# A change to a kernel

A Trainium2 kernel in raw Bass. Each change is traced through the code before it is run; then its result is given, and at the end why.

## The inputs

From the reference program:

~~~python
D_MODEL = 1024
BATCH = 1
SEQ = 512
DEPTH = 1
DEC_BATCH = 1
DEC_SEQ = 64
PAST_LEN = 512
CHUNK = 64
MIX_WIDTH = D_MODEL
R_WIDTH = MIX_WIDTH // 2
R_HEAD = 64
R_HEADS = R_WIDTH // R_HEAD
DECAY_LORA = 64
AAA_LORA = 64
GATE_LORA = 128
R_PROJ = 3 * R_WIDTH + DECAY_LORA + AAA_LORA + GATE_LORA
R_GN_EPS = R_HEAD * 1e-5
M_WIDTH = MIX_WIDTH - R_WIDTH
M_HEADDIM = 64
M_HEADS = M_WIDTH // M_HEADDIM
M_GROUPS = 2
M_STATE = 64
CONV_W = 4
CONV_DIM = M_WIDTH + 2 * M_GROUPS * M_STATE
M_PROJ = M_WIDTH + CONV_DIM + M_HEADS
IN_PROJ = R_PROJ + M_PROJ
N_KEYS = 128
N_EXPERTS = N_KEYS * N_KEYS
P_HEADS = 8
P_QDIM = 256
P_TOPK = 16
PEER_BLOCK = 256
NORM_EPS = 1e-6
kernel_name = 'hymba_rwkv7_mamba2_peer_stream_step'
~~~

The reference program's inputs, by name, type and shape:

~~~text
x_prompt: float32 [1, 512, 1024]
x_sample: float32 [1, 64, 1024]
state_rwkv_shift: float32 [1, 1, 1792]
state_rwkv_wkv: float32 [1, 1, 8, 64, 64]
state_mamba_conv: float32 [1, 1, 3, 768]
state_mamba_ssm: float32 [1, 1, 8, 64, 64]
norm1_w: float32 [1, 1024]
w_in: float32 [1, 1024, 3080]
rwkv_mu: float32 [1, 1792]
rwkv_w0: float32 [1, 512]
rwkv_w2: float32 [1, 64, 512]
rwkv_a0: float32 [1, 512]
rwkv_a2: float32 [1, 64, 512]
rwkv_g2: float32 [1, 128, 512]
rwkv_k_k: float32 [1, 512]
rwkv_k_a: float32 [1, 512]
rwkv_r_k: float32 [1, 8, 64]
rwkv_ln_w: float32 [1, 512]
rwkv_ln_b: float32 [1, 512]
mamba_conv_w: float32 [1, 4, 768]
mamba_conv_b: float32 [1, 768]
mamba_dt_bias: float32 [1, 8]
mamba_A_log: float32 [1, 8]
mamba_D: float32 [1, 8]
mamba_norm_w: float32 [1, 512]
w_out: float32 [1, 1024, 1024]
norm2_w: float32 [1, 1024]
peer_w_q: float32 [1, 1024, 2048]
peer_sub_keys: float32 [1, 2, 128, 128]
peer_u: float32 [1, 16384, 1024]
peer_v: float32 [1, 16384, 1024]
final_norm_w: float32 [1024]
~~~

## The kernel

This version passes the check below. Parts that the changes do not touch are left out, as marked.

~~~python
from collections import namedtuple
from contextlib import ExitStack
import numpy as np
import concourse.bass as bass
from concourse import mybir
F32 = mybir.dt.float32
F32R = mybir.dt.float32r
U32 = mybir.dt.uint32
ALU = mybir.AluOpType
ACT = mybir.ActivationFunctionType
AX_X = mybir.AxisListType.X
P = 128
# ... lines 13 to 15 left out
TOK = SEQ + DEC_SEQ
HALF = TOK // 2
DT = D_MODEL // P
# ... lines 19 to 46 left out
TB = 32
G_STEPS = TOK // (2 * TB)
AHEAD5 = 2 * G_STEPS
AHEAD4 = 38
NH = NG - (AHEAD4 + AHEAD5) // JJ
KEY4, KEY5 = NH * JJ, NH * JJ + AHEAD4
FETCH = 256
C_ID, C_ONE, C_TRI, C_REV, C_DINC, C_DEXC = (P * n for n in range(6))
C_MS = P * 6
C_MSB, C_IDB, C_LTB, C_LEV = (P * 7 + HALF_T * n for n in range(4))
C_DCOL = C_LEV + HALF_T * LEVELS
C_N = C_DCOL + 2
def shape_constants():
    c = np.zeros((P, C_N), np.float32)
    s = np.arange(P)[:, None]
    t = np.arange(P)[None, :]
    c[:, C_ID:C_ID + P] = s == t
    c[:, C_ONE:C_ONE + P] = 1
    c[:, C_TRI:C_TRI + P] = s <= t
    c[:, C_REV:C_REV + P] = s > t
    mid = (s <= HD - 1)
    c[:, C_DINC:C_DINC + P] = DECAY_SCALE * ((s <= t).astype(np.float32) - mid)
    c[:, C_DEXC:C_DEXC + P] = DECAY_SCALE * ((s < t).astype(np.float32) - mid)
    c[:, C_MS:C_MS + P] = s < t
    s, t = s % HALF_T, np.arange(HALF_T)[None, :]
    c[:, C_MSB:C_MSB + HALF_T] = s < t
    c[:, C_IDB:C_IDB + HALF_T] = s == t
    for n in range(LEVELS):
        b = 1 << n
        low = (s // (2 * b) == t // (2 * b)) & (s // b > t // b)
        c[:, C_LEV + HALF_T * n:C_LEV + HALF_T * (n + 1)] = (low | (s == t)) if n else low
        if n == 0:
            high = (s // 2 == t // 2) & (t > s)
            c[:, C_LTB:C_LTB + HALF_T] = high
    c[:, C_DCOL] = DECAY_SCALE * mid[:, 0]
    c[:, C_DCOL + 1] = DECAY_SCALE * (~mid[:, 0])
    return c
def bc(ap, axis, shape):
    return ap.unsqueeze(axis).broadcast_to(shape)
def three_products(pe, out, ah, al, bh, bl, first, last):
    pe.matmul(out, ah, bh, start=first, stop=False)
    pe.matmul(out, ah, bl, start=False, stop=False)
    return pe.matmul(out, al, bh, start=False, stop=last)
class Acts:
    def __init__(self, core, ctx, name, x=None):
        self.x = core.sb(name + "_x", [P, DT, TOK], ctx=ctx) if x is None else x
        self.hi = core.sb(name + "_hi", [P, DT, TOK], F32R, ctx=ctx)
        self.lo = core.sb(name + "_lo", [P, DT, TOK], F32R, ctx=ctx)
class Core:
    def __init__(self, nc, ctx, a):
        self.nc, self.ctx, self.a = nc, ctx, a
        self.psum = ctx.enter_context(nc.psum_tensor("banks", [P, 8, 512], F32))
        self.ident = self.sb("ident", [P, P])
# ... lines 100 to 106 stand in the diff
    def sem(self, name):
        return self.ctx.enter_context(self.nc.semaphore(name))
    def bank(self, n):
        return self.psum[:, n % 8, :]
class Chain:
    def __init__(self, sem):
        self.sem, self.n = sem, 0
    def on(self, eng):
        self.eng = eng
        return self
    def __call__(self, ins):
        ins.then_inc(self.sem, 1)
        self.n += 1
        self.eng.wait_ge(self.sem, self.n)
class Gemm:
    def __init__(self, core, ctx, name, acts, count, dram, banks=(0, 1, 2, 3)):
        self.acts = acts
        self.core, self.count, self.dram, self.banks = core, count, dram, banks
        self.raw = core.sb(name + "_raw", [P, 3, DT * P], ctx=ctx)
        self.wh = core.sb(name + "_wh", [P, 2, DT * P], F32R, ctx=ctx)
        self.wl = core.sb(name + "_wl", [P, 2, DT * P], F32R, ctx=ctx)
        self.loaded = [core.sem(f"{name}_loaded{n}") for n in range(3)]
        self.high = core.sem(name + "_high")
        self.low = core.sem(name + "_low")
        self.done = core.sem(name + "_done")
        self.taken = core.sem(name + "_taken")
    def load(self, sp, c):
        if c >= 3:
            sp.wait_ge(self.low, c - 2)
        sp.dma_start(self.raw[:, c % 3, :], self.dram[c]).then_inc(self.loaded[c % 3], 16)
    def split_high(self, act, c):
        act.wait_ge(self.loaded[c % 3], 16 * (c // 3 + 1))
        if c >= 2:
            act.wait_ge(self.done, c - 1)
        act.activation(self.wh[:, c % 2, :], self.raw[:, c % 3, :], ACT.Copy).then_inc(self.high, 1)
    def split_low(self, pool, c):
        pool.wait_ge(self.high, c + 1)
        pool.tensor_tensor(self.wl[:, c % 2, :], self.raw[:, c % 3, :],
                           self.wh[:, c % 2, :].bitcast(F32), ALU.subtract).then_inc(self.low, 1)
    def multiply(self, pe, c, ready=None):
        pe.wait_ge(self.low, c + 1)
        if c >= 2:
            pe.wait_ge(self.taken, c - 1)
        halves, dts = range(2), range(DT)
        order = [(half, dt) for half in halves for dt in dts] if ready is None else [
            (half, dt) for dt in dts for half in halves]
        for half, dt in order:
            if ready is not None and half == 0:
                pe.wait_ge(ready[0], ready[1] + dt + 1)
            cols, w = slice(half * HALF, (half + 1) * HALF), slice(dt * P, (dt + 1) * P)
            ins = three_products(pe, self.out(c, half), self.wh[:, c % 2, w], self.wl[:, c % 2, w],
                                 self.acts.hi[:, dt, cols], self.acts.lo[:, dt, cols], dt == 0, dt == DT - 1)
        ins.then_inc(self.done, 1)
    def out(self, c, half):
        return self.core.psum[:, self.banks[2 * (c % 2) + half], 0:HALF]
class Norm:
    def __init__(self, core, ctx, name, acts, which, halves, bank, sq=None):
        self.acts = acts
        self.core, self.which, self.halves, self.b = core, which, halves, bank
        self.sq = core.sb(name + "_sq", [P, 2, TOK], ctx=ctx) if sq is None else sq
        self.ctx, self.name = ctx, name
# ... lines 168 to 175 stand in the diff
        self.root = core.sb(name + "_root", [P, TOK], ctx=ctx)
        self.inv = core.sb(name + "_inv", [P, TOK], ctx=ctx)
        self.y = core.sb(name + "_y", [P, self.ny, TOK], ctx=ctx)
    def act_squares(self, act, ready=None):
        for dt in range(DT):
# ... lines 181 to 196 stand in the diff
    def act_high(self, act):
        for dt in range(DT):
# ... lines 199 to 205 stand in the diff
                              1.0 / D_MODEL, NORM_EPS, ALU.mult, ALU.add).then_inc(self.meaned, 1)
        dve.wait_ge(self.rooted, self.which + 1)
        dve.reciprocal(self.inv[:, :], self.root[:, :]).then_inc(self.scaled, 1)
        dve.wait_ge(self.scaled, self.b9 + 1)
        for dt in range(DT + 1):
            if dt < DT:
                if dt >= self.ny:
                    dve.wait_ge(self.low, self.b8 + dt - 1)
                dve.scalar_tensor_tensor(out=self.y[:, dt % self.ny, :], in0=self.acts.x[:, dt, :],
                                         scalar=self.core.norms[:, self.which, dt:dt + 1],
                                         in1=self.inv[:, :], op0=ALU.mult, op1=ALU.mult).then_inc(self.scaled, 1)
            if self.halves and dt:
                dve.wait_ge(self.high, self.b8 + dt)
                dve.tensor_tensor(self.acts.lo[:, dt - 1, :], self.y[:, (dt - 1) % 2, :],
                                  self.acts.hi[:, dt - 1, :].bitcast(F32), ALU.subtract).then_inc(self.low, 1)
class MixParams:
    def __init__(self, core, ctx):
        self.cst = core.sb("shape_constants", [P, C_N], ctx=ctx)
        self.rows = core.sb("param_rows", [P, 8, R_WIDTH], ctx=ctx)
        self.heads_row = core.sb("mamba_D", [P, HEADS], ctx=ctx)
        self.w2 = core.sb("w2", [P, R_WIDTH], ctx=ctx)
        self.g2 = core.sb("g2", [P, R_WIDTH], ctx=ctx)
        self.loaded = core.sem("mix_params_in")
    def load(self, sp, a):
        for dst, src in ((self.cst[:, :], a["consts"]), (self.rows[:, :, :], a["rows"]),
                         (self.heads_row[:, :], a["mamba_D"]), (self.w2[:, :], a["w2"]), (self.g2[:, :], a["g2"])):
            sp.dma_start(dst, src).then_inc(self.loaded, 16)
def project_in(core, following):
    nc, a = core.nc, core.a
    with ExitStack() as ctx:
        acts = Acts(core, ctx, "in")
        norm = Norm(core, ctx, "n1", acts, 0, True, 4)
        gemm = Gemm(core, ctx, "in", acts, NCT, a["w_in"])
        out = core.sb("row_out", [P, 3, XWIN], ctx=ctx)
        pr = core.sb("pr", [P, 2, RWIN + 1], ctx=ctx)
        px = core.sb("px", [P, 2, XWIN + CONV_W - 1], ctx=ctx)
        tmp = core.sb("tmp1", [P, 2, XWIN], ctx=ctx)
        par = core.sb("par1", [P, 3 * RT + XT_ * (CONV_W + 1 + CONV_W - 1)], ctx=ctx)
        mu, shift_in, = par[:, 0:RT], par[:, RT:2 * RT]
        cw = par[:, 3 * RT:3 * RT + XT_ * CONV_W].rearrange("p (x k) -> p x k", k=CONV_W)
        cb = par[:, 3 * RT + XT_ * CONV_W:3 * RT + XT_ * (CONV_W + 1)]
        cst = par[:, 3 * RT + XT_ * (CONV_W + 1):].rearrange("p (x k) -> p x k", k=CONV_W - 1)
        shift_out = core.sb("shift_out", [P, RT, 2], ctx=ctx)
        conv_out = core.sb("conv_out", [P, XT_, 2, CONV_W - 1], ctx=ctx)
        dtp = core.sb("dtp", [8, 4], ctx=ctx)
        dts = core.sb("dts", [8, 3, TOK], ctx=ctx)
        dto = core.sb("dt_out", [8, 2, TOK], ctx=ctx)
        x_in = [core.sem(f"x_in{n}") for n in range(4)]
        ones_in, norms_in = core.sem("ones_in"), core.sem("norms_in")
        par_in = core.sem("par_in")
        zeroed = core.sem("pads_zeroed")
        mixed = core.sem("row_mixed")
# ... lines 258 to 264 left out
        with nc.Block() as block:
            @block.sync
            def _(sp):
                for n in range(4):
                    sp.dma_start(acts.x[:, 2 * n:2 * n + 2, :], a["x"][:, 2 * n:2 * n + 2]).then_inc(x_in[n], 16)
# ... lines 270 to 277 left out
                for c in range(NCT - 1):
# ... lines 279 to 288 left out
                    else:
                        sp.wait_ge(gemm.taken, c + 1)
# ... lines 291 to 308 left out
            def _(pe):
                pe.wait_ge(ones_in, 16)
                norm.pe_sums(pe)
                for c in range(NCT):
                    gemm.multiply(pe, c, ready=(norm.low, norm.b8) if c == 0 else None)
            @block.scalar
            def _(act):
                link = core.chains["act"].on(act)
                norm.act_squares(act, ready=lambda dt: (x_in[dt // 2], 16))
                norm.act_root(act)
                gemm.split_high(act, 0)
                gemm.split_high(act, 1)
                norm.act_high(act)
                act.wait_ge(par_in, 48)
                act.wait_ge(zeroed, 2)
                def row_free(c):
                    if c >= 3:
                        act.wait_ge(sent[c % 3], 16 * (c // 3))
                link(act.activation(dtp[:, 2:3], dtp[:, 1:2], ACT.Exp))
                def silu(x):
                    act.wait_ge(conved, x + 1)
                    row_free(RT + x)
                    act.activation(out[:, (RT + x) % 3, :], tmp[:, 1, :], ACT.Silu, bias=cb[:, x:x + 1]).then_inc(silued, 1)
                for c in range(NCT):
                    act.wait_ge(gemm.done, c + 1)
                    a0, a1 = gemm.out(c, 0), gemm.out(c, 1)
                    n1 = SEQ - HALF
                    if c < RT:
                        if c >= 2:
                            act.wait_ge(mixed, c - 1)
                        row = pr[:, c % 2, :]
                        act.activation(row[:, SEQ + 1:SEQ + 2], shift_in[:, c:c + 1], ACT.Copy)
                        act.activation(row[:, 1:1 + HALF], a0, ACT.Copy)
                        act.activation(row[:, 1 + HALF:1 + SEQ], a1[:, 0:n1], ACT.Copy)
                        act.activation(row[:, SEQ + 2:], a1[:, n1:], ACT.Copy).then_inc(gemm.taken, 1)
                    elif c < RT + XT_:
                        x = c - RT
                        if x >= 2:
                            act.wait_ge(mixed, c - 1)
                        row = px[:, x % 2, :]
                        g = CONV_W - 1
                        act.activation(row[:, g + SEQ:g + SEQ + g], cst[:, x, :], ACT.Copy)
                        act.activation(row[:, g:g + HALF], a0, ACT.Copy)
                        act.activation(row[:, g + HALF:g + SEQ], a1[:, 0:n1], ACT.Copy)
                        act.activation(row[:, g + SEQ + g:], a1[:, n1:], ACT.Copy).then_inc(gemm.taken, 1)
                        if x >= 1:
                            silu(x - 1)
                    elif c < RT + XT_ + ZT:
                        if c == RT + XT_:
                            silu(XT_ - 1)
                        row_free(c)
                        act.activation(out[:, c % 3, 0:HALF], a0, ACT.Silu)
                        act.activation(out[:, c % 3, HALF:TOK], a1, ACT.Silu).then_inc(gemm.taken, 1)
                    else:
                        act.activation(dts[:, 0, 0:HALF], a0[0:8, :], ACT.Identity, bias=dtp[:, 0:1]).then_inc(dtc, 1)
                        act.activation(dts[:, 0, HALF:], a1[0:8, :], ACT.Identity, bias=dtp[:, 0:1]).then_inc(gemm.taken, 1)
                        act.wait_ge(gemm.taken, NCT)
                        link(act.activation(dts[:, 1, :], dts[:, 0, :], ACT.Abs))
                        link(act.activation(dts[:, 2, :], dts[:, 1, :], ACT.Exp, scale=-1.0))
                        act.activation(dts[:, 1, :], dts[:, 2, :], ACT.Ln, bias=1.0).then_inc(dtc, 1)
                    if c + 2 < NCT:
                        gemm.split_high(act, c + 2)
            @block.vector
# ... lines 372 to 377 stand in the diff
                for c in range(RT):
                    dve.wait_ge(gemm.taken, c + 1)
                    row = pr[:, c % 2, :]
                    link(dve.tensor_tensor(tmp[:, 0, 0:RWIN], row[:, 0:RWIN], row[:, 1:], ALU.subtract))
                    dve.tensor_copy(shift_out[:, c, :], row[:, SEQ:SEQ + 2 + DEC_SEQ:DEC_SEQ + 1]).then_inc(tails, 1)
                    if c >= 3:
                        dve.wait_ge(sent[c % 3], 16 * (c // 3))
                    dve.scalar_tensor_tensor(out=out[:, c % 3, 0:RWIN], in0=tmp[:, 0, 0:RWIN], scalar=mu[:, c:c + 1],
                                             in1=row[:, 1:], op0=ALU.mult, op1=ALU.add).then_inc(mixed, 1)
                    dve.wait_ge(mixed, c + 1)
                for x in range(XT_):
                    c = RT + x
                    dve.wait_ge(gemm.taken, c + 1)
                    row = px[:, x % 2, :]
                    dve.tensor_copy(conv_out[:, x, 0, :], row[:, SEQ:SEQ + CONV_W - 1]).then_inc(tails, 1)
                    link(dve.tensor_scalar(tmp[:, 0, :], row[:, 0:XWIN], cw[:, x, 0:1], None, ALU.mult))
                    if x >= 1:
                        dve.wait_ge(silued, x)
                    link(dve.scalar_tensor_tensor(out=tmp[:, 1, :], in0=row[:, 1:1 + XWIN], scalar=cw[:, x, 1:2],
                                                  in1=tmp[:, 0, :], op0=ALU.mult, op1=ALU.add))
                    link(dve.scalar_tensor_tensor(out=tmp[:, 0, :], in0=row[:, 2:2 + XWIN], scalar=cw[:, x, 2:3],
                                                  in1=tmp[:, 1, :], op0=ALU.mult, op1=ALU.add))
                    dve.scalar_tensor_tensor(out=tmp[:, 1, :], in0=row[:, 3:3 + XWIN], scalar=cw[:, x, 3:4],
                                             in1=tmp[:, 0, :], op0=ALU.mult, op1=ALU.add).then_inc(conved, 1)
                    dve.wait_ge(conved, x + 1)
                    dve.tensor_copy(conv_out[:, x, 1, :], row[:, XWIN:XWIN + CONV_W - 1]).then_inc(mixed, 1)
                dve.wait_ge(mixed, RT + XT_)
                dve.wait_ge(dtc, 2)
                link(dve.tensor_scalar(dts[:, 0, :], dts[:, 0, :], 0.0, None, ALU.max))
                link(dve.tensor_tensor(dto[:, 0, :], dts[:, 0, :], dts[:, 1, :], ALU.add))
                dve.tensor_scalar(dto[:, 1, :], dto[:, 0, :], dtp[:, 2:3], -1.0, ALU.mult, ALU.mult).then_inc(dtv, 1)
def tile_parts():
    parts = [(name, 0) for name in ("A1", "A2", "A2b", "A3", "A4", "A5")]
    between = {1: ("C1", "Y1", "S1", "A1"), 2: ("C2", "A2", "Y2", "A2b", "S2"), 3: ("C3", "A3", "Y3", "S3"),
               4: ("A4", "C4"), 5: ("A5",)}
    for i in range(NT):
        parts.append(("B1", i))
        for n in range(1, last_level(i) + 1):
            parts.append((f"L{n}", i))
            for name in between.get(n, ()):
                j = i + {"A": 1, "Y": 0, "S": 0, "C": -1}[name[0]]
                if 0 <= j < NT:
                    parts.append((name, j))
        parts.append(("B5", i))
    return parts + [(f"C{n}", NT - 1) for n in range(1, 5)]
def last_level(i):
    return LEVELS if TILES[i][1] == P else LEVELS - 1
def mixer_jobs():
    jobs = []
    for part, i in tile_parts():
        one = {
            "A1": [("k", "act"), ("w", "dve"), ("a", "dve"), ("r", "act"), ("v", "act"), ("g", "act"),
# ... lines 430 to 440 left out
        }.get(part, [])
        if part[0] == "L":
            n = int(part[1])
# ... lines 444 to 448 left out
class Banks:
    def __init__(self, core, jobs):
        self.core = core
        self.done = core.sem("banks_done")
        self.taken = {"act": core.sem("banks_taken_act"), "dve": core.sem("banks_taken_dve")}
        self.number, self.order, count = {}, [], {"act": 0, "dve": 0}
        for n, (name, i, taker) in enumerate(jobs):
            count[taker] += 1
            self.number[name, i] = n
            self.order.append((self.taken[taker], count[taker]))
# ... lines 459 to 473 left out
def mix(core, params, om):
    nc, a = core.nc, core.a
    with ExitStack() as ctx:
# ... lines 477 to 568 left out
        def run_parts(parts):
            for part, i in tile_parts():
                if part in parts:
                    parts[part](i, *TILES[i])
        def scale_outputs(eng, link, i, T):
# ... lines 574 to 579 left out
            link(eng.tensor_tensor(o, o, ln_b, ALU.add))
            link(eng.tensor_tensor(o, o, t4[0:T], ALU.add))
            eng.tensor_tensor(o, o, gt3[0:T, i % 3], ALU.mult).then_inc(or_rdy, 1)
        with nc.Block() as block:
# ... lines 584 to 930 left out
            def _(pool):
# ... lines 932 to 967 left out
                def y2(i, tok, T, rc, xc):
# ... lines 969 to 971 left out
                    link(TT(ym[0:T], ym[0:T], t2[0:T], ALU.add))
# ... lines 973 to 989 left out
            def _(dve):
# ... lines 991 to 1009 left out
                def a1(i, tok, T, rc, xc):
                    a_fence(dve, i)
                    for n, name in enumerate(("w", "a")):
                        o = b.get(dve, name, i)[0:T, :]
                        b.took(TT(wa[0:T, n, :], o, rows[0:T, n, :], ALU.add), name, i)
                def a2(i, tok, T, rc, xc):
                    dve.wait_ge(ksq, i + 1)
                    dve.tensor_reduce(small[0:T, 0, :], t0[0:T], AX_X, ALU.add).then_inc(knorm_in, 1)
# ... lines 1018 to 1021 left out
                    STT(out=km[0:T], in0=t0[0:T], scalar=1.0, in1=kt[0:T], op0=ALU.add, op1=ALU.mult).then_inc(kmod, 1)
# ... lines 1023 to 1035 left out
                def a4(i, tok, T, rc, xc):
# ... lines 1037 to 1044 left out
                    dve.tensor_reduce(bonus2[0:T, i % 2, :], t1[0:T], AX_X, ALU.add).then_inc(bonus_sum, 1)
# ... lines 1046 to 1061 left out
                def b1(i, tok, T, rc, xc):
# ... lines 1063 to 1069 left out
                    for e in range(2):
# ... lines 1071 to 1076 left out
                        TT(x, x, bc(cst[0:T, C_IDB:C_IDB + HALF_T], 1, [T, 12, HALF_T]), ALU.add).then_inc(first_rdy, 1)
# ... lines 1078 to 1085 left out
                def level(n):
                    def run(i, tok, T, rc, xc):
                        for e in range(2):
                            in_blocks(f"q{n}{e}", i, T, pq[0:T, e], C_LEV + n * HALF_T)
                        if n == 4:
                            dve.wait_ge(ysq, i + 1)
                            link(dve.tensor_reduce(msmall[0:T, 1, 0:2],
                                                   t2[0:T].rearrange("p (g h) d -> p g (h d)", g=2), AX_X, ALU.add))
                            TS(msmall[0:T, 2, 0:2], msmall[0:T, 1, 0:2], 1.0 / 256, NORM_EPS, ALU.mult,
                               ALU.add).then_inc(mnorm_in, 1)
# ... lines 1096 to 1104 left out
                def y2(i, tok, T, rc, xc):
                    o = b.get(dve, "yd", i)[0:T, :]
                    b.wait_taken(dve, "yo1", i)
                    b.took(TT(ym[0:T], h3(o), ym[0:T], ALU.add), "yd", i)
                def y3(i, tok, T, rc, xc):
                    link(TT(t5[:], ht[:, frm[i]], bc(hdec2[:, i % 2, :], 2, [P, 4, HD]), ALU.mult))
                    o = b.get(dve, "st", i)[:, 0:4 * HD]
                    b.took(TT(ht[:, into[i]], h3(o), t5[:], ALU.add), "st", i)
                    b.wait_taken(dve, "st", i)
                def b5(i, tok, T, rc, xc):
                    o = b.get(dve, "s", i)[:, 0:4 * HD]
                    dve.wait_ge(s0d_rdy, 2 * (i + 1))
                    for e in range(2):
                        es = slice(e * HD, (e + 1) * HD)
                        ins = TT(t5[es], h3(o[es]), s0d[es, :, e, :], ALU.add)
                    b.took(ins, "s", i)
                    b.wait_taken(dve, "s", i)
                    TT(st[:, into[i]], t5[:], bc(dec2[:, i % 2, :, 1], 2, [P, 4, HD]), ALU.mult).then_inc(states, 1)
                def c1(i, tok, T, rc, xc):
                    b.wait_taken(dve, "o", i)
                    if i:
                        dve.wait_ge(or_rdy, i)
                    link(dve.tensor_reduce(small_b[0:T, 0, :], os_[0:T], AX_X, ALU.add))
                    link(TS(small_b[0:T, 1, :], small_b[0:T, 0, :], 1.0 / HD, None, ALU.mult))
                    link(TT(os_[0:T], os_[0:T], per_head(small_b[0:T, 1, :], T), ALU.subtract))
                    link(TT(t1[0:T], os_[0:T], os_[0:T], ALU.mult))
                    link(dve.tensor_reduce(small_b[0:T, 2, :], t1[0:T], AX_X, ALU.add))
                    TS(small_b[0:T, 4, :], small_b[0:T, 2, :], 1.0 / HD, GN_EPS, ALU.mult, ALU.add).then_inc(gnorm_in, 1)
                def c3(i, tok, T, rc, xc):
                    dve.wait_ge(gnorm, i + 1)
                    dve.reciprocal(small_b[0:T, 6, :], small_b[0:T, 5, :]).then_inc(ginv, 1)
                    if i == NT - 1:
                        scale_outputs(dve, link, i, T)
                run_parts({"A1": a1, "A2": a2, "A2b": a2b, "A3": a3, "A4": a4, "A5": a5, "Y1": y1, "Y2": y2, "Y3": y3, "B1": b1, "S1": s1, "S2": s2, "B5": b5, "C1": c1, "C3": c3,
                           **{f"L{n}": level(n) for n in range(1, LEVELS)}})
def project_out(core, acts, norm, following):
    nc, a = core.nc, core.a
    with ExitStack() as ctx:
        gemm = Gemm(core, ctx, "wout", acts, DT, a["w_out"])
        om = acts.x
        x_in = [core.sem(f"res_in{n}") for n in range(4)]
        high, low, added = core.sem("o_high"), core.sem("o_low"), core.sem("res_added")
        with nc.Block() as block:
            @block.sync
            def _(sp):
                gemm.load(sp, 0)
                gemm.load(sp, 1)
                gemm.load(sp, 2)
                for n in range(4):
                    sp.wait_ge(low, 2 * n + 2)
                    sp.dma_start(acts.x[:, 2 * n:2 * n + 2, :], a["x"][:, 2 * n:2 * n + 2]).then_inc(x_in[n], 16)
                for c in range(3, DT):
                    gemm.load(sp, c)
                for c in range(3):
                    following.load(sp, c)
            @block.gpsimd
            def _(pool):
                for c in range(DT):
                    gemm.split_low(pool, c)
                for c in range(2):
                    following.split_low(pool, c)
            @block.tensor
            def _(pe):
                for c in range(DT):
                    gemm.multiply(pe, c, ready=(low, 0) if c == 0 else None)
                norm.pe_sums(pe)
            @block.scalar
            def _(act):
                for dt in range(DT):
                    if dt == 2:
                        gemm.split_high(act, 0)
                    act.activation(acts.hi[:, dt, :], om[:, dt, :], ACT.Copy).then_inc(high, 1)
                for c in range(1, DT):
                    gemm.split_high(act, c)
                for c in range(2):
                    following.split_high(act, c)
                norm.act_squares(act, ready=lambda dt: (gemm.taken, dt + 1))
            @block.vector
            def _(dve):
                for dt in range(DT):
                    dve.wait_ge(high, dt + 1)
                    dve.tensor_tensor(acts.lo[:, dt, :], om[:, dt, :], acts.hi[:, dt, :].bitcast(F32),
                                      ALU.subtract).then_inc(low, 1)
                for c in range(DT):
                    dve.wait_ge(x_in[c // 2], 16)
                    dve.wait_ge(gemm.done, c + 1)
                    for half in range(2):
# ... lines 1192 to 1197 stand in the diff
    for c in range(nq):
        for _ in range(4 if c == 4 else 2 if c > 4 else 0):
            jobs.append(("hidden", h))
            h += 1
        jobs.append(("q", c))
    return jobs + [("hidden", n) for n in range(h, AHEAD4)]
def route(core, norm, gemm, jobs, sel, numbers):
    nc, a = core.nc, core.a
    with ExitStack() as ctx:
        def sb(name, *shape, dt=F32):
            return core.sb(name, list(shape), dt, ctx)
        NC = 2 * P_HEADS
        job_of_q = {n: j for j, (kind, n) in enumerate(jobs) if kind == "q"}
        exp_after = {job_of_q[2 * h + 4]: h for h in range(P_HEADS - 2)}
        exp_after.update({job_of_q[NC - 1] + 3: P_HEADS - 2, job_of_q[NC - 1] + 10: P_HEADS - 1})
        match_after = {j - 1 + side: (h, side) for j, h in exp_after.items() for side in range(2)}
        gelu = sb("gelu_ahead", P, 2, TOK)
        gelu_sent = [core.sem(f"gelu_ahead_sent{n}") for n in range(2)]
        keys = sb("sub_keysT", P, 2, N_KEYS)
        ranks = numbers[:, 0:TOPK]
        qT = sb("qT", P, 2, TOK)
        sc = sb("scores", P, 2, NT, N_KEYS)
        left = sb("scores_left", P, NT, N_KEYS)
        val = sb("top_values", P, 2, NT, TOPK)
        idx = sb("top_index", P, 2, NT, TOPK, dt=U32)
        idf = sb("top_index_f", P, 2, 2, NT, TOPK)
        match = sb("rank_match", P, 2, NT, TOPK * TOPK)
        cand = sb("candidates", P, NT, TOPK * TOPK)
        cleft = sb("candidates_left", P, NT, TOPK * TOPK)
        tv = sb("pick_values", P, 2, NT, TOPK)
        tp = sb("pick_pos", P, NT, TOPK, dt=U32)
        rk = sb("pick_rank", P, 2, NT, TOPK, dt=U32)
        rkf = sb("pick_rank_f", P, 2, NT, TOPK)
        gsum = sb("gate_sum", P, NT, 2)
        picks = sb("picks", P, NT, 3, SEL)
        par_in = core.sem("route_in")
        s_done, s_taken = core.sem("scores_done"), core.sem("scores_taken")
        ranked, zeroed = core.sem("ranked"), core.sem("scores_zeroed")
        e_in, e_out = core.sem("gate_args"), core.sem("gate_exps")
        picked, turned, sel_out = core.sem("picked"), core.sem("picks_turned"), core.sem("picks_out")
        matched, keyed = core.sem("ranks_matched"), core.sem("keys_matched")
        with nc.Block() as block:
            @block.sync
            def _(sp):
                sp.dma_start(keys[:, :, :], a["keysT"]).then_inc(par_in, 16)
                sp.dma_start(numbers[:, :], a["ranks"]).then_inc(par_in, 16)
                def send(j):
                    kind, n = jobs[j]
                    if kind == "hidden":
                        sp.wait_ge(gemm.taken, j + 1)
                        sp.dma_start(a["hidden"][n], gelu[:, n % 2, :]).then_inc(gelu_sent[n % 2], 16)
                LAG = 4
# ... lines 1250 to 1270 left out
            def _(pe):
                def scores(c):
                    pe.wait_ge(gemm.taken, job_of_q[c] + 1)
# ... lines 1274 to 1281 left out
                for j, (kind, n) in enumerate(jobs):
                    gemm.multiply(pe, j, ready=(norm.low, norm.b8) if j == 0 else None)
# ... lines 1284 to 1294 left out
            def _(act):
# ... lines 1296 to 1307 left out
                norm.act_root(act)
                norm.act_high(act)
                for j, (kind, n) in enumerate(jobs):
# ... lines 1311 to 1313 left out
                    if kind == "q":
                        if n >= 2:
                            act.wait_ge(s_done, n - 1)
                        act.activation(qT[:, n % 2, 0:HALF], gemm.out(j, 0), ACT.Copy)
                        act.activation(qT[:, n % 2, HALF:], gemm.out(j, 1), ACT.Copy).then_inc(gemm.taken, 1)
                    else:
                        if n >= 2:
                            act.wait_ge(gelu_sent[n % 2], 16 * (n // 2))
                        act.activation(gelu[:, n % 2, 0:HALF], gemm.out(j, 0), ACT.Gelu)
                        act.activation(gelu[:, n % 2, HALF:], gemm.out(j, 1), ACT.Gelu).then_inc(gemm.taken, 1)
# ... lines 1324 to 1333 left out
            def _(dve):
                link = core.chains["dve"].on(dve)
                def top16(values, index, source, rest, read=None):
# ... lines 1337 to 1342 left out
                    if read is None:
# ... lines 1344 to 1353 left out
                def finish_picks(h):
                    hs = slice(h * TOPK, (h + 1) * TOPK)
                    for side in range(2):
                        dve.wait_ge(keyed, 2 * h + side + 1)
                        e4 = match[:, side].rearrange("p n (a b) -> p n a b", a=TOPK)
                        dve.tensor_reduce(picks[:, :, side, hs], e4, AX_X, ALU.add).then_inc(picked, 1)
                    dve.wait_ge(e_out, h + 1)
                    link(dve.tensor_reduce(gsum[:, :, 0], tv[:, h % 2], AX_X, ALU.add))
# ... lines 1362 to 1365 left out
                norm.dve(dve)
                dve.wait_ge(par_in, 32)
                for h in range(P_HEADS):
# ... lines 1369 to 1377 left out
                    link(dve.tensor_tensor(c4, bc(val[:, 0], 3, grid), bc(val[:, 1], 2, grid), ALU.add))
# ... lines 1379 to 1392 left out
class U:
    def __init__(self, core, ctx):
# ... lines 1395 to 1399 left out
        self.high, self.low = core.sem("u_high_done"), core.sem("u_low_done")
# ... lines 1401 to 1403 left out
    def split_high(self, act, g, jj):
        act.wait_ge(self.loaded[jj // 2], g * 16 + 16)
        act.activation(self.hi[:, jj % 2], self.raw[:, jj // 2, jj % 2], ACT.Copy).then_inc(self.high, 1)
    def split_low(self, pool, g, jj):
        pool.wait_ge(self.high, g * JJ + jj + 1)
        pool.tensor_tensor(self.lo[:, jj % 2], self.raw[:, jj // 2, jj % 2], self.hi[:, jj % 2].bitcast(F32),
                           ALU.subtract).then_inc(self.low, 1)
def spread_gates(core, acts, u, sel, iota):
    nc, a = core.nc, core.a
    with ExitStack() as ctx:
# ... lines 1414 to 1429 left out
        TAKE = {4: (0, 0), 8: (0, 1), 12: (1, 0), 15: (1, 1)}
        SPLIT = {2: (1, 0), 9: (0, 1)}
        DTS = 4 * DT // PER
# ... lines 1433 to 1440 left out
        def hid_bank(s, half):
            return core.psum[:, 4 + 2 * s + half, 0:HALF]
# ... lines 1443 to 1474 left out
        def pool_spread(pool):
            def low(it, s):
# ... lines 1477 to 1479 left out
            low(0, 0)
            with pool.Fori(0, steps) as it:
                low(it, 1)
                low(it + 1, 0)
            pool.wait_ge(u_low, 2 * steps + 3)
            pool.sem_inc(u.low, 1)
            u.split_low(pool, 0, 1)
        def pe_spread(pe):
            pe.sem_inc(hid_done, 4)
            with pe.Fori(0, steps) as it:
                for g in range(PER):
# ... lines 1491 to 1497 left out
                    s, half, dt0 = g * DTS // (2 * DT), g * DTS // DT % 2, g * DTS % DT
                    if dt0 == 0:
                        pe.wait_ge(u_low, it * 2 + s + 1 + 2)
                        pe.wait_ge(gelu_done, it * 4 + 2 * s + half + 1)
                    cols = slice(half * HALF, (half + 1) * HALF)
                    for dt in range(dt0, dt0 + DTS):
                        w = slice(dt * P, (dt + 1) * P)
                        ins = three_products(pe, hid_bank(s, half), uh[:, s, w], ul[:, s, w],
                                             acts.hi[:, dt, cols], acts.lo[:, dt, cols], dt == 0, dt == DT - 1)
                    if dt == DT - 1:
                        ins.then_inc(hid_done, 1)
        def act_spread(act):
# ... lines 1510 to 1526 left out
            def step(it, last):
                for g in range(PER):
# ... lines 1529 to 1538 left out
                    if g in TAKE:
                        s, half = TAKE[g]
                        act.wait_ge(hid_done, it * 4 + 2 * s + half + 1 + 4)
                        if half == 0:
                            act.wait_ge(gelu_sent[s], 16 * it + 16)
                        act.activation(gelu[:, s, half * HALF:(half + 1) * HALF], hid_bank(s, half),
# ... lines 1545 to 1554 left out
            act.sem_inc(u.high, 1)
# ... lines 1556 to 1601 left out
def experts(core, acts, u, spread, following):
    nc, a = core.nc, core.a
    with ExitStack() as ctx:
# ... lines 1605 to 1626 left out
        def groups(whole, loaded, before=None, after=None, align=None):
# ... lines 1628 to 1650 left out
        def sp_whole(sp, g, par, first, last):
            for s in range(2):
                if not first:
                    sp.wait_ge(u.low, (g - 1) * JJ + 2 * s + 2)
# ... lines 1655 to 1682 left out
        def hidden(pe, g):
            for jj in range(JJ):
                n = g * JJ + jj
                pe.wait_ge(u.low, n + 1)
                pe.wait_ge(gelu_done, n + 1)
                for half in range(2):
                    o = core.psum[:, 2 * (jj % 2) + half, 0:HALF]
                    cols = slice(half * HALF, (half + 1) * HALF)
                    for dt in range(DT):
                        w = slice(dt * P, (dt + 1) * P)
                        ins = three_products(pe, o, u.hi[:, jj % 2, w], u.lo[:, jj % 2, w],
                                             acts.hi[:, dt, cols], acts.lo[:, dt, cols], dt == 0, dt == DT - 1)
                ins.then_inc(hid_done, 1)
        def out(pe, g, par):
            for k in range(OUTS):
                dt, half, q = k // 2, k % 2, k // 4
# ... lines 1699 to 1701 left out
                o = core.psum[:, 4 + k % 4, 0:HALF]
                for jj in range(JJ):
# ... lines 1704 to 1706 left out
                    cols = slice(half * HALF, (half + 1) * HALF)
# ... lines 1708 to 1721 left out
        def act_whole(act, g, par, first, last):
            for jj in range(JJ):
# ... lines 1724 to 1726 left out
                for half in range(2):
                    ins = act.activation(gelu[:, jj % 2, half * HALF:(half + 1) * HALF],
                                         core.psum[:, 2 * (jj % 2) + half, 0:HALF], ACT.Gelu)
# ... lines 1730 to 1735 left out
            for q in range(4):
                split_v_high(act, g, q)
        def act_loaded(act, g, par):
            for q in range(4):
                gated_high(act, g, par, q)
                split_v_high(act, g, q)
        def gate(dve, g, par, jj, made):
            dve.wait_ge(*made)
            if jj == 0:
                dve.wait_ge(g_in[par], 8 * (g - par) + 16)
            dve.wait_ge(w_low, g * JJ + jj + 1)
            dve.tensor_tensor(prod[:, jj % 2, :], gelu[:, jj % 2, :], gates[:, par, :, jj],
                              ALU.mult).then_inc(prod_done, 1)
        def gated_low(dve, g, par, jj):
            dve.wait_ge(w_high, g * JJ + jj + 1)
            dve.tensor_tensor(wl[:, par, jj, :], prod[:, jj % 2, :], wh[:, par, jj, :].bitcast(F32),
                              ALU.subtract).then_inc(w_low, 1)
        def dve_whole(dve, g, par, first, last):
            for jj in range(JJ):
                gate(dve, g, par, jj, (gelu_done, g * JJ + jj + 3))
                gated_low(dve, g, par, jj)
            for q in range(4):
                if not first:
                    add_out(dve, g - 1, q)
                split_v_low(dve, g, q)
        def dve_loaded(dve, g, par):
            for q in range(4):
                gate(dve, g, par, q, (h_in[q % 2], g * 32 + (16 * (q // 2 + 1) - 32 * NH)))
                add_out(dve, g - 1, q)
                gated_low(dve, g, par, q)
                split_v_low(dve, g, q)
        def add_out(dve, g, q):
            for k in range(4 * q, 4 * q + 4):
                x = acts.x[:, k // 2, (k % 2) * HALF:(k % 2 + 1) * HALF]
                dve.wait_ge(out_done, g * OUTS + k + 1 + O2)
                dve.tensor_tensor(x, core.psum[:, 4 + k % 4, 0:HALF], x, ALU.add).then_inc(out_added, 1)
        norm = Norm(core, following, "n3", acts, 2, False, 0, sq=prod)
        def act_before(act):
            spread.act(act)
            act.sem_inc(gelu_done, 2)
        def act_after(act):
            norm.act_squares(act, ready=lambda dt: (out_added, NG * OUTS + 4 - OUTS + 2 * dt + 2))
        def pe_before(pe):
            pe.sem_inc(out_done, O2)
            spread.pe(pe)
            spread.gate_banks_read(pe)
            spread.ahead_banks_read(pe)
        def dve_before(dve):
            spread.dve(dve)
            dve.sem_inc(prod_done, 2)
            dve.sem_inc(w_low, 2)
            dve.sem_inc(out_added, 4)
# ... lines 1788 to 1793 stand in the diff
                groups(sp_whole, sp_loaded, spread.sp)(sp)
            @block.gpsimd
            def _(pool):
                spread.pool(pool)
                for jj in range(2, JJ):
                    u.split_low(pool, 0, jj)
                with pool.Fori(0, NH - 1) as it:
                    for jj in range(JJ):
                        u.split_low(pool, it + 1, jj)
            @block.tensor
            def _(pe):
                groups(pe_whole, pe_loaded, pe_before, align=FETCH)(pe)
                out(pe, NG - 1, 1)
                norm.pe_sums(pe)
            @block.scalar
            def _(act):
                groups(act_whole, act_loaded, act_before, act_after)(act)
            @block.vector
            def _(dve):
                groups(dve_whole, dve_loaded, dve_before, dve_after)(dve)
        return norm
def finish(core, norm):
    nc, a = core.nc, core.a
    stored = core.sem("y_stored")
    norm.make_room()
    with nc.Block() as block:
        @block.sync
        def _(sp):
            for dt in range(DT):
                sp.wait_ge(norm.scaled, norm.b9 + dt + 2)
                sp.dma_start(a["y"][:, dt, :], norm.y[:, dt, :]).then_inc(stored, 16)
            sp.wait_ge(stored, 16 * DT)
        @block.scalar
        def _(act):
            norm.act_root(act)
        @block.vector
        def _(dve):
            norm.dve(dve)
def build(nc, a):
    with ExitStack() as ctx:
        core = Core(nc, ctx, a)
        x = core.sb("res_x", [P, DT, TOK])
        with ExitStack() as both:
            params = MixParams(core, both)
            project_in(core, params)
            mix(core, params, x)
        acts = Acts(core, ctx, "res", x)
        u = U(core, ctx)
        with ExitStack() as inner:
            sel = core.sb("picks_by_token", [P, 3, TOK], ctx=inner)
            numbers = core.sb("numbers", [P, N_KEYS], ctx=inner)
            with ExitStack() as both:
                jobs = route_jobs(2 * P_HEADS)
                tiles = [a["w_q"][n] if kind == "q" else a["u"][KEY4 + n] for kind, n in jobs]
                norm = Norm(core, both, "n2", acts, 1, True, 4)
                gemm = Gemm(core, both, "q", acts, len(jobs), tiles)
                project_out(core, acts, norm, gemm)
                route(core, norm, gemm, jobs, sel, numbers)
            spread = spread_gates(core, acts, u, sel, numbers)
        norm = experts(core, acts, u, spread, ctx)
        finish(core, norm)
# ... lines 1855 to 1922 left out
~~~

## The check

Each version is built for the chip and then run in the instruction-level simulator with its race detector on. The run must end, and the outputs must be finite and agree with the reference within bounds. A version can fail by a data race, a semaphore race, a deadlock, NaN or inf, wrong values, a read of memory that it has not written, or a refusal by the build. The simulator fills memory that was never written with NaN and refuses most reads of bytes that still belong to an earlier tile.

## Change 1, to the kernel above

~~~diff
--- before.py
+++ after.py
@@ -100,7 +100,7 @@
         self.ones = self.sb("ones", [P, P])
         self.norms = self.sb("norms", [P, 3, DT])
         self.norm_sems = [self.sem("norm_" + n) for n in
-                          ("squared", "summed", "meaned", "rooted", "scaled", "high", "low")]
+                          ("squared", "added", "summed", "meaned", "rooted", "scaled", "high", "low")]
         self.chains = {name: Chain(self.sem(name + "_chain")) for name in ("pe", "act", "pool", "dve")}
     def sb(self, name, shape, dt=F32, ctx=None):
         return (ctx or self.ctx).enter_context(self.nc.sbuf_tensor(name, shape, dt))
@@ -168,8 +168,8 @@
         self.ny = 2 if halves else DT
         if halves:
             self.make_room()
-        self.squared, self.summed, self.meaned, self.rooted, self.scaled, self.high, self.low = core.norm_sems
-        self.b8, self.b9 = which * DT, which * (DT + 1)
+        self.squared, self.added, self.summed, self.meaned, self.rooted, self.scaled, self.high, self.low = core.norm_sems
+        self.b6, self.b8, self.b9 = which * (DT - 2), which * DT, which * (DT + 1)
     def make_room(self):
         core, ctx, name = self.core, self.ctx, self.name
         self.mean = core.sb(name + "_mean", [P, TOK], ctx=ctx)
@@ -181,16 +181,21 @@
             if ready is not None:
                 act.wait_ge(*ready(dt))
             if dt >= 2:
-                act.wait_ge(self.summed, self.b8 + dt - 1)
-            act.activation(self.sq[:, dt % 2, :], self.acts.x[:, dt, :], ACT.Square).then_inc(self.squared, 1)
+                act.wait_ge(self.added, self.b6 + dt - 1)
+            act.activation(self.sq[:, min(dt, 1), :], self.acts.x[:, dt, :], ACT.Square).then_inc(self.squared, 1)
+    def dve_add(self, dve, dt):
+        dve.wait_ge(self.squared, self.b8 + dt + 1)
+        dve.wait_ge(self.added, self.b6 + dt - 1)
+        dve.tensor_tensor(self.sq[:, 0, :], self.sq[:, 0, :], self.sq[:, 1, :], ALU.add).then_inc(self.added, 1)
     def pe_sums(self, pe):
-        for dt in range(DT):
-            pe.wait_ge(self.squared, self.b8 + dt + 1)
+        pe.wait_ge(self.added, self.b6 + DT - 2)
+        for part in range(2):
+            if part:
+                pe.wait_ge(self.squared, self.b8 + DT)
             for half in range(2):
                 ins = pe.matmul(self.core.psum[:, self.b + half, 0:HALF], self.core.ones[:, :],
-                                self.sq[:, dt % 2, half * HALF:(half + 1) * HALF],
-                                start=dt == 0, stop=dt == DT - 1)
-            ins.then_inc(self.summed, 1)
+                                self.sq[:, part, half * HALF:(half + 1) * HALF], start=part == 0, stop=part == 1)
+        ins.then_inc(self.summed, 1)
     def act_root(self, act):
         act.wait_ge(self.meaned, 2 * (self.which + 1))
         act.activation(self.root[:, :], self.mean[:, :], ACT.Sqrt).then_inc(self.rooted, 1)
@@ -199,7 +204,7 @@
             act.wait_ge(self.scaled, self.b9 + dt + 2)
             act.activation(self.acts.hi[:, dt, :], self.y[:, dt % 2, :], ACT.Copy).then_inc(self.high, 1)
     def dve(self, dve):
-        dve.wait_ge(self.summed, self.b8 + DT)
+        dve.wait_ge(self.summed, self.which + 1)
         for half in range(2):
             cols = slice(half * HALF, (half + 1) * HALF)
             dve.tensor_scalar(self.mean[:, cols], self.core.psum[:, self.b + half, 0:HALF],
@@ -372,6 +377,8 @@
             def _(dve):
                 link = core.chains["dve"].on(dve)
                 dve.wait_ge(norms_in, 16)
+                for dt in range(1, DT - 1):
+                    norm.dve_add(dve, dt)
                 norm.dve(dve)
                 dve.wait_ge(par_in, 48)
                 dve.wait_ge(zeroed, 2)
@@ -1192,6 +1199,8 @@
                         x = acts.x[:, c, half * HALF:(half + 1) * HALF]
                         ins = dve.tensor_tensor(x, gemm.out(c, half), x, ALU.add)
                         ins.then_inc((added, gemm.taken)[half], 1)
+                    if c >= 2:
+                        norm.dve_add(dve, c - 1)
                 dve.wait_ge(gemm.taken, DT)
 def route_jobs(nq):
     jobs, h = [], 0
@@ -1788,6 +1797,8 @@
         def dve_after(dve):
             for q in range(4):
                 add_out(dve, NG - 1, q)
+                for dt in range(max(2 * q - 1, 1), 2 * q + 1):
+                    norm.dve_add(dve, dt)
         with nc.Block() as block:
             @block.sync
             def _(sp):
~~~

### Trace

1. The diff, hunk by hunk.
   - `Core`: adds one semaphore, `norm_added`, to `norm_sems`.
   - `Norm.__init__`: unpacks eight names and adds `self.b6 = which * (DT - 2)`.
   - `act_squares`, `dve_add`, `pe_sums`: the buffer `sq` is used as accumulator (slot 0) and incoming square (slot 1). DVE adds them, and PE sums the two slots into banks `self.b` and `self.b + 1`, incrementing `summed` once.
   - `Norm.dve`: waits `summed >= which + 1`.
   - `project_in`, vector: `dve_add` for dt 1..6 before `norm.dve`.
   - `project_out`, vector: inside the column loop, `norm.dve_add(dve, c - 1)` when `c >= 2`.
   - `experts`, `dve_after`: `dve_add` calls interleaved with `add_out`.

2. Names and counts. The list has eight names, and the unpacking takes eight in the same order. DT = 1024/128 = 8, so each norm adds 8 to `squared`, 6 to `added` (dt 1..6) and 1 to `summed`. Bases are `b8` = 0, 8, 16; `b6` = 0, 6, 12; and for `summed`, `which` = 0, 1, 2. All three match, provided each caller issues six adds. `project_in`: `range(1, 7)` gives six. `project_out`: c = 2..7 gives dt 1..6. `experts`: q = 0 gives an empty range, q = 1 gives 1, 2, q = 2 gives 3, 4, and q = 3 gives 5, 6. The counts agree.

3. Does the slot protocol of `sq` hold within one norm? Take which = 0.
   - ACT dt 0 writes slot 0 and dt 1 writes slot 1, without waiting on `added`. These are different slots.
   - DVE dt 1 waits `squared >= 2` and `added >= 0`, then writes slot 0 and makes `added` 1.
   - ACT dt 2 waits `added >= 1` and overwrites slot 1, whose reader has finished.
   - Middle trip: DVE dt 4 waits `squared >= 5` and `added >= 3`, so its own earlier write to slot 0 has completed. The Trainium skill's VectorE page warns that the drain does not make a same-engine read after write safe; this wait covers it.
   - Last: ACT dt 7 waits `added >= 6`, and its square stays in slot 1. PE reads slot 0 after `added >= 6` and slot 1 after `squared >= 8`.
   
   The total is all eight squares. `squared` is incremented only by ACT and `added` only by DVE, so no semaphore race appears.

4. Are the operands legal? The new `tensor_tensor` has two SBUF inputs, both starting at partition 0, with its output exactly over in0; the element mapping is identical. The matmul operands keep their F32 types. Each half lies in its own bank: `start` at part 0, `stop` at part 1, so neither half clears the other's bits. `ins` after the loop is the last matmul (part 1, half 1). Matmuls complete in program order, so one increment covers all four. This closes.

5. `project_in`: can DVE wait there for something behind it? ACT runs `norm.act_squares` first, needing only `x_in` and `added`. DVE issues the six adds right after `norms_in`. PE runs `pe_sums` after `ones_in` and before any multiply. ACT dt 2 needs add 1, which needs squares 0 and 1. No loop arises, and the norm continues.

6. `project_out`: here the adds sit inside the loop that evacuates the gemm. On DVE, trip c waits `gemm.done >= c + 1`, adds both halves, and increments `gemm.taken` on half 1. For c >= 2 it then blocks in `dve_add(c - 1)`. The first such call, at c = 2, needs `squared >= 8 + 1 + 1 = 10`, the square of dt 1. When does ACT issue that square?

7. ACT's program order in `project_out` is: the eight `acts.hi` activations with `split_high(0)` among them; then `for c in range(1, DT): gemm.split_high(act, c)`; then `following.split_high` twice; and only then `norm.act_squares`. So `squared` stays at 8 until `split_high(7)` has passed. That call has `act.wait_ge(self.done, c - 1)`, meaning `gemm.done >= 6`.

8. What does `done >= 6` need? It needs `multiply(5)` on PE, which has `pe.wait_ge(self.taken, c - 1)` before its matmuls, meaning `taken >= 4`. `taken` reaches 4 only in DVE trip c = 3. By hand:
   - multiply 0 and 1 have no `taken` wait: `done` = 2.
   - DVE c = 0 and c = 1: `taken` = 2, no `dve_add`. multiply 2 (needs 1) and 3 (needs 2) run: `done` = 4.
   - DVE c = 2: `taken` = 3, then it blocks on `squared >= 10`. multiply 4 (needs 3) runs: `done` = 5.
   - ACT `split_high(6)` needs `done >= 5` and passes. `split_high(7)` needs 6 and blocks.
   - PE `multiply(5)` needs `taken >= 4`, has 3, and blocks.

   DVE waits for ACT, ACT for PE, and PE for DVE.

9. Could any other increment break the ring? `squared` is incremented only in `act_squares`, all on ACT behind `split_high(7)`. This `gemm` is the new "wout" object with its own `done` and `taken`. `done` comes only from `multiply` on PE, and `taken` only from the DVE residual loop, once per c. Raw loads do not change that: the three waits close on themselves whatever SP and Pool do. Engine queues issue in order, and PE's reorder window only pulls LDWEIGHTS ahead, so no blocked wait is passed. Before the change DVE never waited on ACT's squares in this loop, so `taken` ran on to 8.

10. `experts`, briefly: at q = 1 DVE waits for square dt 2, whose `ready` asks for 6 of the last group's 16 `out_added`. By then 8 are issued. At q = 3, square dt 6 needs 14, with 16 issued. ACT reaches `act_after` after its groups; parts of those lines are left out. `sq=prod` is first rewritten by ACT under the `ready` wait, and DVE's own writes follow `squared`. No fault shows in the printed lines, and the run does not get that far.

11. Weighing: the slot protocol, counts, operands and PSUM flags hold, and the first norm works. The fault in `project_out` does not depend on timing. DVE stops at c = 2 on `squared >= 10`, ACT at `split_high(7)` on `done >= 6`, and PE at `multiply(5)` on `taken >= 4`. Nothing printed earlier raises a race or a bad value. The forecast is a deadlock in the output projection.

Verdict before the run: it deadlocks (chance of passing: 2 in 100).

### Result

The version deadlocked.

~~~text
DeadlockException: Deadlock detected!
simulate(): machine quiescent with 48 timeline(s) still parked — deadlock:
  core 0 I-6435: parked on SemWait { wait: SyncWait { sync_type: semaphore, id: 190, ant_name: Some("wout_high"), wait_mode: sem_ge_imm, wait_value: Some(8), wait_reg: None }, receive_overhead_ns: 35 }
  core 0 I-6700: parked on SemWait { wait: SyncWait { sync_type: semaphore, id: 193, ant_name: Some("wout_taken"), wait_mode: sem_ge_imm, wait_value: Some(4), wait_reg: None }, receive_overhead_ns: 29 }
~~~

## Trying a fix

Step 8 found this ring. `wout_taken` at 4 is PE in `multiply(5)`; `wout_high` at 8 is Pool in `split_low(7)`, starved by ACT's blocked `split_high(7)`. The cut message shows two of 48 waits. The adds must follow the whole residual loop.

~~~diff
--- before.py
+++ after.py
@@ -1200,7 +1200,7 @@
                         ins = dve.tensor_tensor(x, gemm.out(c, half), x, ALU.add)
                         ins.then_inc((added, gemm.taken)[half], 1)
-                    if c >= 2:
-                        norm.dve_add(dve, c - 1)
                 dve.wait_ge(gemm.taken, DT)
+                for dt in range(1, DT - 1):
+                    norm.dve_add(dve, dt)
 def route_jobs(nq):
     jobs, h = [], 0
~~~

DVE now raises `taken` to 8 without waiting for a square, so PE finishes every multiply, ACT passes `split_high(7)` and reaches its squares. The six adds then alternate with them as in `project_in`, and the bases for the third norm stay right. No buffer or semaphore is added. The remaining risk is a fault in `experts`, which the deadlock hid: there `sq=prod` is shared and some ACT lines are left out. The printed waits there close, so a pass is likely. Chance of passing: 90 in 100.

The patched version passed the check.

The pass confirms that the ring in `project_out` is gone and that `experts` hid no second fault from this check; the patched version was not run on a chip. The patch cures the fault and keeps the DVE sums. It gives up the overlap of the adds with the residual loop. "The adds must follow the whole residual loop" is too strong: `multiply(5)` needs only `taken >= 4`, so they could start once trip c = 3 has raised `taken`.

## Why change 1 failed

Waits that engines hold on each other in a closed ring cannot be met, whatever the timing; the code's own waits close this one. Before the change DVE waited for no square in this loop, so `taken` ran on to 8 and Scalar's late squares did no harm. A chip would hang too: the Trainium skill's page on debugging hangs names an unsatisfiable set of waits as a cause.

The trace in hindsight. The forecast was right, and steps 6 to 8, which hold, decided it. Step 10 rested partly on left-out lines of `groups` and `act_whole`. The patched version keeps the adds in `dve_after` and passes, which settles that doubt in the simulator. The slot protocol, the counts and the operands of steps 2 to 4 stand in the patched version too, with the same six adds per norm.

To carry over. When a wait on another engine's result is added, find where that engine issues the result in its own program order, and check that nothing before it needs, directly or through a third engine, what the waiting engine issues only after the wait. In a loop that frees buffers, this includes its later trips.
